# A change to a kernel

A Trainium2 kernel in Tile. Each change is traced through the code before it is run; then its result is given, and at the end why.

## The inputs

From the reference program:

~~~python
D_MODEL = 2048
BATCH = 1
SEQ = 256
DEPTH = 2
N_MIXERS = 2
N_S5_LAYERS = (DEPTH + N_MIXERS - 1) // N_MIXERS
N_ATTN_LAYERS = DEPTH // N_MIXERS
S5_GROUP = 16
S5_GROUPS = D_MODEL // S5_GROUP
S5_STATE = 64
S5_DIRS = 2
S5_DT_MIN = 1e-3
S5_DT_MAX = 1e-1
HEAD_DIM = 64
N_Q_HEADS = D_MODEL // HEAD_DIM
N_KV_HEADS = 4
GQA_GROUP = N_Q_HEADS // N_KV_HEADS
WINDOW = 128
BLOCK = 128
ROPE_THETA = 10000.0
D_FF = 4 * D_MODEL
NORM_EPS = 1e-6
NEG_INF = -1e30
kernel_name = "hybrid_s5_swa_sqrelu_encoder"
~~~

The reference program's inputs, by name, type and shape:

~~~text
x: float32 [1, 256, 2048]
positions: int32 [1, 256]
s5_norm: float32 [1, 2048]
s5_a_re: float32 [1, 2, 128, 64]
s5_a_im: float32 [1, 2, 128, 64]
s5_log_step: float32 [1, 2, 128]
s5_b_re: float32 [1, 2, 128, 64, 16]
s5_b_im: float32 [1, 2, 128, 64, 16]
s5_c_re: float32 [1, 2, 128, 16, 64]
s5_c_im: float32 [1, 2, 128, 16, 64]
s5_d: float32 [1, 2048]
s5_w_glu_a: float32 [1, 2048, 2048]
s5_w_glu_b: float32 [1, 2048, 2048]
attn_norm: float32 [1, 2048]
attn_w_qkv: float32 [1, 2048, 2560]
attn_q_gain: float32 [1, 64]
attn_k_gain: float32 [1, 64]
attn_sink: float32 [1, 32]
attn_w_o: float32 [1, 2048, 2048]
mlp_norm: float32 [2, 2048]
mlp_w_up: float32 [2, 2048, 8192]
mlp_w_down: float32 [2, 8192, 2048]
~~~

## The kernel

This version passes the check below. Parts that the changes do not touch are left out, as marked.

~~~python
import math
from contextlib import ExitStack
import numpy as np
import concourse.bass as bass
import concourse.tile as tile
from concourse import mybir
from concourse.masks import make_identity
F32 = mybir.dt.float32
F32R = mybir.dt.float32r
I32 = mybir.dt.int32
AF = mybir.ActivationFunctionType
ALU = mybir.AluOpType
AX = mybir.AxisListType
P = 128
D = 2048
L = 256
FF = 8192
G = 128
T = 4
NC = L // T
KT = D // P
EPS = 1e-6
KQ = ((0, 1, 2, 3), (0, 1, 2, 3))
NEG = -1e30
HS = ((0, 5, 6, 7, 12, 13, 14, 15, 16), (1, 9, 10, 11, 19, 20, 21, 22, 23))
OT = 0.2
PF, EE, ER = 1, 6, 0.3
SB, SC = 0, 1
EK = {1: 7, 3: 6, 5: 5, 6: 4}
GM, GL, GA, GC = 1, 2, 3, 6
WP = range(9, 33)
QH = ("v", "vv", "vv", "v") + ("vv", "g") * 8
UH = ("vv", "vv", "gggg", "vv", "vv")
OH = ("v",) * 16
class Arena:
    def __init__(self, pool, bounds):
        self.pool, self.live = pool, {}
        self.slots = [[lo, hi, None, None] for lo, hi in zip(bounds, bounds[1:])]
    def get(self, name, shape, dtype=F32, top=False, at=None, lo=0):
        size = -(-int(np.prod(shape)) // 32) * 32
        kind = F32R if dtype == F32R else F32
        fits = []
        for s in self.slots:
            regs = sorted(r for r in self.live.values() if s[0] <= r[0] < s[1])
            if regs and s[2] != kind:
                continue
            end = max(s[0], lo)
            for a, b in regs + [(s[1], s[1])]:
                if at is not None:
                    if end <= at and at + size <= a:
                        fits.append((s, at))
                elif a - end >= size:
                    fits.append((s, a - size if top else end))
                end = max(end, b)
        assert fits and name not in self.live, (name, size, at, self.live)
        s, at = fits[-1 if top else 0]
        if s[2] != kind:
            tag = "slot%d" % s[0]
            s[2], s[3] = kind, self.pool.tile([P, s[1] - s[0]], kind, name=tag, tag=tag)
        self.live[name] = (at, at + size)
        at -= s[0]
        v = s[3][:, at:at + int(np.prod(shape))]
        if dtype != kind:
            v = v.bitcast(dtype)
        if len(shape) > 1:
            ax = "abcdef"[:len(shape)]
            v = v.rearrange("p (%s) -> p %s" % (" ".join(ax), " ".join(ax)), **dict(zip(ax, shape)))
        return v
    def free(self, *names):
        for n in names:
            for k in [k for k in self.live if k == n or k.startswith(n + "#")]:
                del self.live[k]
    def ring(self, name, n, shape, dtype=F32, at=None, lo=0):
        size = -(-int(np.prod(shape)) // 32) * 32
        return Ring([self.get("%s#%d" % (name, i), shape, dtype, at=None if at is None else at + i * size, lo=lo)
                     for i in range(n)])
class Ring:
    def __init__(self, tiles):
        self.tiles, self.i = tiles, -1
    def next(self):
        self.i = (self.i + 1) % len(self.tiles)
        return self.tiles[self.i]
class Scope:
    def __init__(self, ar, name, bufs, lo=0):
        self.ar, self.name, self.bufs, self.rings, self.lo = ar, name, bufs, {}, lo
    def reserve(self, name, n, dtype=F32, bufs=None):
        if name not in self.rings:
            self.rings[name] = self.ar.ring(self.name + "." + name, bufs or self.bufs, [n],
                                            F32R if dtype == F32R else F32, lo=self.lo)
    def tile(self, shape, dtype, name, bufs=None):
        n = int(np.prod(shape[1:]))
        self.reserve(name, n, dtype, bufs)
        t = self.rings[name].next()[:, :n]
        if dtype not in (F32, F32R):
            t = t.bitcast(dtype)
        if len(shape) > 2:
            ax = "abcdef"[:len(shape) - 1]
            t = t.rearrange("p (%s) -> p %s" % (" ".join(ax), " ".join(ax)), **dict(zip(ax, shape[1:])))
        return t
    def close(self):
        for n in self.rings:
            self.ar.free(self.name + "." + n)
def interleave(main, *others):
    others = [[g, r, 0.0] for g, r in others]
    for _ in main:
        for o in list(others):
            o[2] += o[1]
            while o[2] >= 1:
                o[2] -= 1
                if next(o[0], o) is o:
                    others.remove(o)
                    break
    for o in others:
        for _ in o[0]:
            pass
def later(g, n):
    for _ in range(n):
        yield
    yield from g
def steps(g, n):
    for _ in range(n):
        next(g, None)
def early(g, n):
    for _ in range(3 * n):
        yield next(g, None)
def drain(g):
    for _ in g:
        pass
class Kernel:
    def __init__(self, ctx, tc, d):
        self.ctx, self.tc, self.nc, self.d = ctx, tc, tc.nc, d
        nc = tc.nc
        self.const = ctx.enter_context(tc.tile_pool(name="const", bufs=1))
        self.ps = ctx.enter_context(tc.tile_pool(name="ps", bufs=8, space=bass.MemoryType.PSUM))
        self.small = ctx.enter_context(tc.tile_pool(name="small", bufs=2))
        self.ident = self.const.tile([P, P], F32, name="ident")
        make_identity(nc, self.ident)
        self.ones = self.const.tile([P, P], F32, name="ones")
        nc.vector.memset(self.ones, 1.0)
        self.ar = Arena(self.const, [0, 7168, 13312, 15360, 19456, 23552, 31744, 39936, 44032, 48128, 49664, 52224])
    def bank(self):
        return self.ps.tile([P, 512], F32, name="bank")
    def rsqrt_steps(self, y, v, n):
        e = self.nc.vector
        hv = self.small.tile([P, n], F32, name="rs_h")
        t = self.small.tile([P, n], F32, name="rs_t")
        e.tensor_scalar(y.bitcast(I32), v.bitcast(I32), -0.5, 1597463007.0, op0=ALU.mult, op1=ALU.add)
        e.tensor_scalar_mul(hv, v, -0.5)
        for _ in range(3):
            if n == 1:
# ... lines 151 to 157 left out
    def rsqrt(self, y, v, n):
        drain(self.rsqrt_steps(y, v, n))
    def exp_steps(self, out, x, n, pool, r, res=None):
        v = self.nc.vector
        k = pool.tile([P, n], F32, name="ex_k")
        e = pool.tile([P, n], I32, name="ex_e")
        xc = pool.tile([P, n], F32, name="ex_x")
# ... lines 165 to 184 left out
    def sincos_steps(self, s, c, x, n, pool, k=None):
        nc, v = self.nc, self.nc.vector
        k = pool.tile([P, n], F32, name="sc_k") if k is None else k
        r = pool.tile([P, n], F32, name="sc_r")
        h = pool.tile([P, n], F32, name="sc_h")
# ... lines 190 to 211 left out
    def sincos(self, *a):
        drain(self.sincos_steps(*a))
    def cmul(self, e, o, a, b, t):
        e.tensor_mul(t[0], a[0], b[0])
        e.tensor_mul(t[1], a[1], b[1])
        e.tensor_sub(o[0], t[0], t[1])
        e.tensor_mul(t[0], a[0], b[1])
        e.tensor_mul(t[1], a[1], b[0])
        e.tensor_add(o[1], t[0], t[1])
    def s5_setup(self):
        nc, d, ar = self.nc, self.d, self.ar
        v, g, a, pe = nc.vector, nc.gpsimd, nc.scalar, nc.tensor
        prm = ar.get("prm", [3, G], at=45568)
        nc.sync.dma_start(prm, d["prm"])
# ... lines 226 to 241 left out
        rstd = self.small.tile([P, T], F32, name="rstd")
        def norm():
            ss = tp.tile([P, 2, T], F32, name="ss")
            for h in range(2):
                for t in range(T):
                    a.activation(sq[:, :32], xc[:, h, :, t, :], AF.Square, accum_out=ss[:, h, t:t + 1])
                yield
            sps = self.bank()
            for h in range(2):
                pe.matmul(sps[:, :T], lhsT=dd, rhs=ss[:, h], start=(h == 0), stop=(h == 1))
            ms = tp.tile([P, T], F32, name="ms")
            v.tensor_scalar(ms, sps[:, :T], 1.0 / D, EPS, op0=ALU.mult, op1=ALU.add)
            for h in range(2):
                gb = gn[:, h].rearrange("p (g o c) -> p g o c", g=32, o=1).broadcast_to([P, 32, T, 16])
                g.tensor_mul(xc[:, h], xc[:, h], gb)
            self.ms = ms
        def scale(h):
            for t in range(T):
                xb = xc[:, h, :, t, :].rearrange("p g (o c) -> p g o c", o=1).broadcast_to([P, 32, 2, 16])
                o = u2[h].rearrange("p g x (t c) -> p g x t c", t=T)[:, :, :, T - 1 - t, :]
                a.mul(o, xb, rstd[:, t:t + 1])
                yield
        def utrans(h):
            for i in range(0, 32, 4):
                yield
                b = self.bank()
                for j in range(4):
                    pe.transpose(b[:, j * P:(j + 1) * P], u2[h][:, i + j].rearrange("p x c -> p (x c)"), self.ident)
                a.copy(self.u[h][:, i:i + 4].rearrange("p g r c -> p (g r c)"), b)
        def u_scale():
            with self.tc.issue_after(self.evac.ins):
                drain(scale(1))
            ar.free("xc")
        def u_trans(h):
            drain(utrans(h))
            ar.free("u2%d" % h)
        def tables():
            are, aim, lst = prm[:, 0], prm[:, 1], prm[:, 2]
            tb4 = self.bank().rearrange("p (k g) -> p k g", k=4)
            mag, xr, xi, sn, cs = (tp.tile([P, G], F32, name=n) for n in ("mag", "xr", "xi", "sn", "cs"))
            step = tb4[:, 0]
            lam = self.lam = tb.tile([P, 2, 5, G], F32, name="lam")
            t2 = self.t2 = tb.tile([P, 2, 5, G], F32, name="t2")
# ... lines 285 to 294 left out
        def powers():
            lam, t2 = self.lam, self.t2
            for o, x, n in ((2, 1, 1), (3, 1, 2)):
                ov, av = lam[:, :, o:o + n], lam[:, :, x:x + n]
                br, bi = (lam[:, i:i + 1, x + n - 1:x + n].broadcast_to([P, 2, n, G]) for i in range(2))
                tv = t2[:, :, 0:n]
                v.tensor_mul(ov, av, br)
                v.tensor_mul(tv, av, bi)
                v.tensor_sub(ov[:, 0], ov[:, 0], tv[:, 1])
                v.tensor_add(ov[:, 1], ov[:, 1], tv[:, 0])
            H = P // 2
            tab = self.tab
            for lo in (0, H):
                s = slice(lo, lo + H)
                lr = lam[s, 0, 1:T + 1][:, ::-1] if lo else lam[s, 0, 1:T + 1]
                li = lam[s, 1, 1:T + 1][:, ::-1] if lo else lam[s, 1, 1:T + 1]
                a.copy(tab[s, 1], lr)
                v.scalar_tensor_tensor(tab[s, 0], lr, -1.0, li, op0=ALU.mult, op1=ALU.subtract)
                v.tensor_sub(tab[s, 2], li, lr)
            tabp = [self.bank()[:, :n * T * H].rearrange("p (k t g) -> p k t g", k=n, t=T) for n in (2, 1)]
            a.copy(tabp[0], tab[:, :2, :, :H])
            a.copy(tabp[1], tab[:, 2:, :, :H])
            self.tabp = [tabp[0][:, 0], tabp[0][:, 1], tabp[1][:, 0]]
            lb = self.lb = self.bank().rearrange("p (r q g) -> p r q g", r=2, q=2)
            for r, q, i, sg in ((0, 0, 0, 1.0), (0, 1, 1, 1.0), (1, 0, 1, -1.0), (1, 1, 0, 1.0)):
                a.mul(lb[:, r, q], lam[:, i, 4], sg)
# ... lines 321 to 326 left out
        def out_tables():
            H = P // 2
# ... lines 329 to 331 left out
            den, nr = (tp.tile([P, G], F32, name=n) for n in ("step", "mag"))
            f = tb.tile([P, 2, G], F32, name="f")
            g.tensor_mul(t0, are, are)
            g.tensor_mul(t1, aim, aim)
            g.tensor_add(den, t0, t1)
            v.reciprocal(den, den)
            g.tensor_scalar_add(nr, lam[:, 0, 1], -1.0)
            ni = lam[:, 1, 1]
            g.tensor_mul(t0, nr, are)
            g.tensor_mul(t1, ni, aim)
            g.tensor_add(t0, t0, t1)
            g.tensor_mul(f[:, 0], t0, den)
            g.tensor_mul(t0, ni, are)
            g.tensor_mul(t1, nr, aim)
            g.tensor_sub(t0, t0, t1)
            g.tensor_mul(f[:, 1], t0, den)
            yield
            fl = tb.tile([P, 2, T, G], F32, name="fl")
            fb = [f[:, i:i + 1].broadcast_to([P, T, G]) for i in range(2)]
            self.cmul(g, (fl[:, 0], fl[:, 1]), (lam[:, 0, :T], lam[:, 1, :T]), fb, (t2[:, 0, :T], t2[:, 1, :T]))
            yield
# ... lines 353 to 362 left out
    def s5_a(self, h):
        nc, d = self.nc, self.d
        v, g, a, pe = nc.vector, nc.gpsimd, nc.scalar, nc.tensor
        H = P // 2
        e = v if h == 0 else g
        u, tab = self.u[h], self.tab
        def statein(b, pin):
            for i in range(0, 8, 4):
                bk = self.bank()
                for j in range(4):
                    gl = b * 8 + i + j
                    for ri in range(2):
                        for dr in range(2):
                            uu = u[:, gl // 2, gl % 2, :] if dr == 0 else u[:, gl // 2, gl % 2, ::-1]
                            c = (4 * ri + j) * NC
                            pe.matmul(bk[dr * H:(dr + 1) * H, c:c + NC],
                                      lhsT=pin[i // 4][:, j, ri, dr * H:(dr + 1) * H], rhs=uu, start=True, stop=True)
                o = self.states(h, b)[:, :, :, i:i + 4].rearrange("p k r g -> p r g k")
# ... lines 381 to 383 left out
                else:
                    self.evac = a.copy(o, bv)
        prev = None
        for b in range(8):
# ... lines 388 to 393 left out
            for k, src in ((0, bc[:, 1]), (1, bs), (2, bc[:, 0])):
                tb = self.tabp[k][:, :, g0:g0 + 8] if h == 0 else tab[:, k, :, g0:g0 + 8]
                tb = tb.rearrange("p t (g o) -> p g t o", o=1).broadcast_to([P, 8, T, 16])
                sb = src.rearrange("p g (o c) -> p g o c", o=1).broadcast_to([P, 8, T, 16])
                e.tensor_mul(q[:, :, k], tb, sb)
                yield
            pin = [self.r_pin.next(), None]
            for i in range(0, 8, 2):
                if i == 4:
# ... lines 403 to 408 left out
                    pin[1] = self.r_pin.next()
                bk = self.bank()
                for j in range(2):
                    qf = q[:, i + j].rearrange("p k t c -> p (k t c)")
                    for ri in range(2):
                        pe.transpose(bk[:, (2 * j + ri) * P:(2 * j + ri + 1) * P], qf[:, ri * H:ri * H + P], self.ident)
                po = pin[i // 4][:, i % 4:i % 4 + 2].rearrange("p g r c -> p (g r c)")
                if h == 0 and i % 4:
                    v.tensor_copy(po, bk)
                else:
                    self.evac = a.copy(po, bk)
                yield
            prev = (b, pin)
        statein(*prev)
        yield
    def states(self, h, b):
        return self.st[h][:, :, :, b * 8:(b + 1) * 8]
    def s5_scan(self, h):
        v = self.nc.vector
        n, st, t = 64, self.st[h], self.sct
        lb = self.lb[:, :, :, h * n:(h + 1) * n]
        xy = self.bank()[:, :4 * n].rearrange("p (r q g) -> p r q g", r=2, q=2)
        for k in range(1, NC):
            yield v.tensor_mul(xy, lb, st[:, k - 1].rearrange("p r (o g) -> p r o g", o=1).broadcast_to([P, 2, 2, n]))
            yield v.tensor_add(t, xy[:, 0], st[:, k])
            yield v.tensor_add(st[:, k], xy[:, 1], t)
    def s5_expand_steps(self, e, h, b, at):
# ... lines 436 to 439 left out
        E = self.ex[h, b] = self.ar.get("E%d%d" % (h, b), [8, 2 * T, 16], at=at)
        w = self.wt
        for dr in range(2):
            o = E[:, :, T * dr:T * dr + T, :]
            yield
            for k, dst in ((0, o), (1, w)):
                tb = self.ta[:, k, g0:g0 + 8, dr * T:dr * T + T].rearrange("p g (s o) -> p g s o", o=1).broadcast_to([P, 8, T, 16])
                cb = bc[:, k, :, dr, :].rearrange("p g (o c) -> p g o c", o=1).broadcast_to([P, 8, T, 16])
                e.tensor_mul(dst, tb, cb)
            e.tensor_add(o, o, w)
    def s5_expand(self, *a):
        drain(self.s5_expand_steps(*a))
    def s5_kern(self, h, b, at=None):
# ... lines 453 to 456 left out
        E = self.ex[h, b]
        if (h, m) not in self.tp:
            self.tp[h, m] = self.ar.get("tp%d%d" % (h, m), [16, 64], at=at)
        bk = self.bank()
        o = bk.rearrange("p (g t c) -> p g t c", g=8, t=T)
        w = bz[:, :544]
        sk = bz[:, 544:672].rearrange("p (g c) -> p g c", g=8)
        def mm(q, g, t, lhsT, rhs, start=False, stop=False):
            self.km = nc.tensor.matmul(o[q * 32:(q + 1) * 32, g, t], lhsT=lhsT, rhs=rhs, start=start, stop=stop, skip_group_check=True)
# ... lines 466 to 481 left out
        x = b % 2 * 8
        self.kev = nc.scalar.copy(self.tp[h, m][:, x:x + 8].rearrange("p g c -> p (g c)"), bk)
    def s5_shift(self, h, b, eng):
        a = self.nc.scalar
        H = P // 2
        so = self.so[h, b] = self.r_so.next()
        sv = self.states(h, b).rearrange("p k r g -> p g r k")
        for ri, cp in ((0, a.copy), (1, eng)):
            s = slice(ri * H, (ri + 1) * H)
            cp(so[s, :, 0, 1:NC], sv[0:H, :, ri, 0:NC - 1])
            cp(so[s, :, 1, 0:NC - 1], sv[H:P, :, ri, 0:NC - 1][:, :, ::-1])
    def s5_inner(self, h, m):
        H = P // 2
        y = self.ybk[h, m] = self.bank()
        u, tp = self.u[h], self.tp[h, m]
        for x in range(2):
            for j in range(8):
                c = (x * 4 + j // 2) * 64
                self.nc.tensor.matmul(y[j % 2 * H:(j % 2 + 1) * H, c:c + 64], lhsT=u[:, m * 8 + x * 4 + j // 2, j % 2, :], rhs=tp[:, x * 8 + j],
                                      start=(x == 0 and j < 2), stop=False, skip_group_check=True)
        self.ar.free("tp%d%d" % (h, m))
    def s5_out(self, h, b):
        pe = self.nc.tensor
        H = P // 2
        E, so, y = self.ex[h, b], self.so[h, b], self.ybk[h, b // 2]
        for j in range(0, 8, 2):
            c = ((b % 2) * 4 + j // 2) * 64
            for n in range(2):
                for r in range(2):
                    self.om = pe.matmul(y[r * H:(r + 1) * H, c:c + 64], lhsT=so[:, j + r, n, :], rhs=E[:, j + r, n * T:(n + 1) * T, :], start=False,
                              stop=(n == 1), skip_group_check=True)
        self.ar.free("E%d%d" % (h, b))
# ... lines 514 to 517 left out
    def s5_ztrans(self, h, kq):
        z = self.zt[h, kq]
        bk = self.bank()
        for t in range(T):
            self.nc.tensor.transpose(bk[:, t * P:(t + 1) * P], z[:, t], self.ident)
        bv = bk.rearrange("p (t r c) -> p r t c", t=T, r=2)
        o = [self.z[h][:, kq, :, i].rearrange("p r (t c) -> p r t c", t=T) for i in range(2)]
        self.nc.scalar.copy(o[0], bv)
        self.nc.vector.tensor_sub(o[1], bv, o[0].bitcast(F32))
    def wload(self):
        if self.wsrc:
# ... lines 529 to 536 left out
            for i, e in enumerate(how):
                c = slice(i * m, (i + 1) * m)
                self.nc.scalar.copy(hi[:, c], raw[:, c])
                (self.nc.gpsimd if e == "g" else self.nc.vector).tensor_sub(lo[:, c], raw[:, c], hi[:, c].bitcast(F32))
            self.wq.append((hi, lo))
    def wring(self, n):
        ar = self.ar
        ar.free("wraw", "whi", "wlo")
        at = ((9216, 10240), (13312, 14336, 15360), (16384, 17408, 18432)) if n < D else \
            ((19456, 21504), (7168, 9216, 11264), (13312, 15360, 17408))
        self.wr = [Ring([ar.get("%s#%d" % (m, o), [n], dt, at=o) for o in a])
                   for m, dt, a in zip(("wraw", "whi", "wlo"), (F32, F32R, F32R), at)]
    def wnext(self, ahead=1):
        while len(self.wq) < 1 + ahead and self.wsrc and not (self.wq and self.wsrc[0] is None):
            self.wload()
        return self.wq.pop(0)
    def mm3(self, out, xh, xl, wh, wl, first, last):
        pe = self.nc.tensor
        pe.matmul(out, lhsT=xh, rhs=wh, start=first, stop=False)
        pe.matmul(out, lhsT=xl, rhs=wh, start=False, stop=False)
        pe.matmul(out, lhsT=xh, rhs=wl, start=False, stop=last)
    def norm_begin(self, n):
        self.gain_src = self.d["gains"][n]
        self.act = self.ar.get("act", [KT, 2, L], F32R, at=23552)
        self.ss = self.small.tile([P, 2, 4], F32, name="ss")
    def norm_gain(self, cb):
        gain = self.tmp.tile([P, 512], F32, name="gain")
        self.nc.sync.dma_start(gain, self.gain_src[:, cb * 512:(cb + 1) * 512])
        return gain
    def norm_pre(self, cb, tt, gain, hg):
        nc = self.nc
        r = self.resid[:, tt, cb * 512:(cb + 1) * 512]
        nc.gpsimd.tensor_mul(hg, r, gain)
        sq = self.tmp.tile([P, 512], F32, name="sq")
        nc.scalar.activation(sq, r, AF.Square, accum_out=self.ss[:, tt, cb:cb + 1])
    def norm_post(self, cb, tt, hg):
        nc = self.nc
        bk = self.bank()
        for j in range(4):
            nc.tensor.transpose(bk[:, j * P:(j + 1) * P], hg[:, j * P:(j + 1) * P], self.ident)
        o = self.act[:, cb * 4:(cb + 1) * 4, :, tt * P:(tt + 1) * P]
        bv = bk.rearrange("p (k c) -> p k c", k=4)
        self.posted = (nc.scalar.copy(o[:, :, 0], bv), nc.vector.tensor_sub(o[:, :, 1], bv, o[:, :, 0].bitcast(F32)))
    def norm_end(self, tt):
        nc = self.nc
        if tt == 0:
            self.rstd = self.small.tile([P, 2], F32, name="rstd")
        ms = self.small.tile([P, 1], F32, name="ms")
        nc.vector.reduce_sum(ms, self.ss[:, tt, :], axis=AX.X)
        nc.vector.tensor_scalar(ms, ms, 1.0 / D, EPS, op0=ALU.mult, op1=ALU.add)
        self.rsqrt(self.rstd[:, tt:tt + 1], ms, 1)
    def rstd_row(self, rb):
        nc = self.nc
        bk = self.bank()
        for tt in range(2):
            dg = self.small.tile([P, P], F32, name="dg")
            nc.vector.tensor_scalar_mul(dg, self.ident, self.rstd[:, tt:tt + 1])
            nc.tensor.matmul(bk[:, tt * P:(tt + 1) * P], lhsT=self.ones, rhs=dg, start=True, stop=True)
        nc.vector.tensor_copy(rb, bk[:, :L])
    def zk(self, kt):
        return self.z[kt // 8][:, KQ[kt // 8][(kt % 8) // 2], kt % 2]
    def glu_mm(self, bk, kts):
        n = 1
        for i, kt in enumerate(kts):
            if i % n == 0:
                wh, wl = self.wnext()
                n = wh.shape[1] // 1024
                wh, wl = (w.rearrange("p (n x c) -> p n x c", n=n, x=2) for w in (wh, wl))
            for tt in range(2):
                xh, xl = (self.zk(kt)[:, j, tt * P:(tt + 1) * P] for j in range(2))
                for x in range(2):
                    self.mm3(bk[tt][x], xh, xl, wh[:, i % n, x], wl[:, i % n, x], kt == kts[0], kt == kts[-1])
            yield
    def glu_banks(self):
        return [[self.bank() for _ in range(2)] for _ in range(2)]
    def glu_early(self):
        self.part = {}
        for cb in (1, 2, 3, 0):
            bk = self.glu_banks()
            if cb:
                yield from self.glu_mm(bk, range(8))
                gp = self.part[cb] = self.ar.get("gp#%d" % cb, [2, 2, 512], lo=31744)
                for tt in range(2):
                    for x in range(2):
                        self.nc.scalar.copy(gp[:, tt, x], bk[tt][x])
            else:
                self.bk0 = bk
# ... lines 624 to 628 left out
    def glu_post(self, cb, bk):
# ... lines 630 to 633 left out
        for tt in range(2):
# ... lines 635 to 640 left out
            sg = self.tmp.tile([P, 512], F32, name="sq")
            nc.scalar.activation(sg, yb, AF.Sigmoid)
            y = self.tmp.tile([P, 512], F32, name="hg")
# ... lines 644 to 648 left out
        for tt in range(2):
            self.norm_post(cb, tt, hg[tt])
            yield
    def glu_rest(self):
        post = None
        for cb in range(4):
            bk = self.glu_banks() if cb else self.bk0
            mm = self.glu_mm(bk, range(8, KT)) if cb else self.mm0
            if post is None:
                drain(mm)
            else:
                next(mm)
                interleave(mm, (post, 0.7))
            post = self.glu_post(cb, bk)
        return post
    def mlp(self, nxt, fin):
        nc, ar = self.nc, self.ar
        pe = nc.tensor
        last = nxt is None
        pool = Scope(ar, "ml", 2, 48128)
        rb = pool.tile([P, L], F32, name="rb", bufs=1)
        hTs = [ar.get("hT#%d" % i, [n, L], at=o) for i, (n, o) in enumerate(((32, 31744), (16, 39936), (16, 44032)))]
        def hT(kt):
            return hTs[0][:, kt] if kt < 32 else hTs[kt // 16 - 1][:, kt % 16]
        act = self.act
        def up_mm(bk, wh, wl, kts):
            for kt in kts:
                pe.matmul(bk, lhsT=wh[:, kt], rhs=act[:, kt].rearrange("p x c -> p (x c)"), start=(kt == 0), stop=False)
                pe.matmul(bk[:, :L], lhsT=wl[:, kt], rhs=act[:, kt, 0], start=False, stop=(kt == KT - 1))
        def up_post(fb, bk):
            t = pool.tile([P, L], F32, name="up_t")
            nc.scalar.copy(t, bk[:, L:])
            s = pool.tile([P, L], F32, name="up_s")
            nc.vector.tensor_add(s, bk[:, :L], t)
            nc.vector.scalar_tensor_tensor(s, s, 0.0, rb, op0=ALU.max, op1=ALU.mult)
            nc.scalar.activation(hT(fb), s, AF.Square)
        def wup():
            return (w.rearrange("p (k c) -> p k c", k=KT) for w in self.wnext())
# ... lines 687 to 689 left out
        for fb in range(2):
            wh, wl = wup()
            bk = self.bank()
            up_mm(bk, wh, wl, range(12))
            early.append((bk, wh, wl))
            next(fin)
        drain(fin)
        for tt in range(2):
# ... lines 698 to 704 left out
        for fb in range(2, FF // P):
            wh, wl = wup()
            bk = self.bank()
            up_mm(bk, wh, wl, range(KT))
            if post:
                up_post(*post)
            post = (fb, bk)
        NK = FF // P
        def split(kt):
            hh = pool.tile([P, L], F32R, name="hh", bufs=3)
            hl = pool.tile([P, L], F32R, name="hl", bufs=3)
            nc.scalar.copy(hh, hT(kt))
            nc.vector.tensor_sub(hl, hT(kt), hh.bitcast(F32))
            return hh, hl
        def down(kt, tt, hh, hl, wh, wl, cbs=range(4)):
            ts = slice(tt * P, (tt + 1) * P)
            for x, w in ((hh, wh), (hl, wh), (hh, wl)):
                for cb in cbs:
                    pe.matmul(bks[tt][cb], lhsT=x[:, ts], rhs=w[:, cb * 512:(cb + 1) * 512],
                              start=(kt == 0 and w is wh and x is hh), stop=(kt == NK - 1 and w is wl))
        nx = split(0)
        w0 = self.wnext()
        up_post(*post)
        ar.free("act")
        bks = [[self.bank() for _ in range(4)] for _ in range(2)]
        pend = []
        for kt in range(NK):
# ... lines 732 to 745 left out
        ar.free("hT")
        if not last:
            self.norm_begin(nxt)
        def end(tt, cb):
            cs = slice(cb * 512, (cb + 1) * 512)
            gain = None if last else gains[:, cs]
            nc.vector.tensor_add(self.resid[:, tt, cs], self.resid[:, tt, cs], bks[tt][cb])
            if last:
                nc.sync.dma_start(self.d["out"][:, tt, cs], self.resid[:, tt, cs])
            else:
                self.norm_pre(cb, tt, gain, hx[:, tt, cb])
                if cb == 3:
                    self.norm_end(tt)
        def post(tt):
            for cb in range(4):
                self.norm_post(cb, tt, hx[:, tt, cb])
                yield
        for tt in range(2):
            n = 0 if last else len(pend) - 1
            for p in pend[:n]:
                down(p[0], tt, *p[1:])
            for cb in range(4):
                for p in pend[n:]:
                    down(p[0], tt, *p[1:], cbs=(cb,))
                end(tt, cb)
        pool.close()
        if not last:
            drain(post(0))
            return post(1)
    def attn(self, fin):
        pool = Scope(self.ar, "at", 2, 39936)
        fin = self.attn_(pool, fin)
        pool.close()
        self.ar.free("aT")
        return fin
    def attn_setup(self, pool):
        nc, d, v = self.nc, self.d, self.nc.vector
        pos = pool.tile([P, 2], I32, name="pos", bufs=1)
        fr = pool.tile([P, 32], F32, name="fr", bufs=1)
        gq = pool.tile([P, 2, 64], F32, name="gq", bufs=1)
        self.bias = pool.tile([P, 2, L], F32, name="bias", bufs=1)
        self.sink = pool.tile([P, 32], F32, name="sink", bufs=1)
        for t, n in ((pos, "pos"), (fr, "freq"), (gq, "qkg"), (self.bias, "band"), (self.sink, "sink")):
            nc.gpsimd.dma_start(t, d[n])
        pf = pool.tile([P, 2], F32, name="pf", bufs=1)
        v.tensor_copy(pf, pos)
        self.ropeA = pool.tile([P, 2, 2, 64], F32, name="ropeA", bufs=1)
        self.ropeB = pool.tile([P, 2, 2, 64], F32, name="ropeB", bufs=1)
        ang = pool.tile([P, 2, 32], F32, name="ang", bufs=1)
        sn = pool.tile([P, 64], F32, name="sn", bufs=1)
        cs = pool.tile([P, 64], F32, name="cs", bufs=1)
        for tt in range(2):
            v.tensor_scalar_mul(ang[:, tt], fr, pf[:, tt:tt + 1])
        self.sincos(sn, cs, ang.rearrange("p t f -> p (t f)"), 64, pool)
        for x in range(2):
            for tt in range(2):
                s, c = sn[:, tt * 32:(tt + 1) * 32], cs[:, tt * 32:(tt + 1) * 32]
                v.tensor_mul(self.ropeA[:, x, tt, :32], c, gq[:, x, :32])
                v.tensor_mul(self.ropeA[:, x, tt, 32:], c, gq[:, x, 32:])
                v.scalar_tensor_tensor(self.ropeB[:, x, tt, :32], s, -1.0, gq[:, x, 32:], op0=ALU.mult, op1=ALU.mult)
                v.tensor_mul(self.ropeB[:, x, tt, 32:], s, gq[:, x, :32])
    def rope(self, pool, src, n, x, tt):
        v = self.nc.vector
        t1 = pool.tile([P, n, 2, 32], F32, name="rp_a") if n == 8 else self.tmp.tile([P, n, 2, 32], F32, name="gain")
        t2 = pool.tile([P, n, 2, 32], F32, name="rp_b", bufs=1) if n == 8 else self.tmp.tile([P, n, 2, 32], F32, name="sq")
        sv = src.rearrange("p (n s c) -> p n s c", n=n, s=2)
        A = self.ropeA[:, x, tt].rearrange("p (o s c) -> p o s c", o=1, s=2).broadcast_to([P, n, 2, 32])
        B = self.ropeB[:, x, tt].rearrange("p (o s c) -> p o s c", o=1, s=2).broadcast_to([P, n, 2, 32])
        v.tensor_mul(t1, sv, A)
        v.tensor_mul(t2, sv[:, :, ::-1], B)
        self.nc.gpsimd.tensor_add(t1, t1, t2)
        return t1.rearrange("p n s c -> p (n s c)")
    def head_r(self, pool, src, n, tt, scale, name):
        nc, v = self.nc, self.nc.vector
        sq = self.tmp.tile([P, 512], F32, name="sq")
        nc.scalar.activation(sq[:, :n * 64], src, AF.Square, scale=self.rstd[:, tt:tt + 1])
        ms = self.small.tile([P, n], F32, name="hms")
        v.reduce_sum(ms, sq[:, :n * 64].rearrange("p (n c) -> p n c", n=n), axis=AX.X)
        v.tensor_scalar(ms, ms, 1.0 / 64, EPS, op0=ALU.mult, op1=ALU.add)
        r = pool.tile([P, n], F32, name=name)
        self.rsqrt(r, ms, n)
        v.tensor_scalar(r, r, self.rstd[:, tt:tt + 1], scale, op0=ALU.mult, op1=ALU.mult)
        return r
    def attn_head(self, pool, g, banks):
        nc, v, a, pe = self.nc, self.nc.vector, self.nc.scalar, self.nc.tensor
        kT, vt = self.kT, self.vt
        def stages(tt):
            s = {}
            def rot():
                s["r"] = self.head_r(pool, banks[tt], 8, tt, 0.125, "r8")
                s["q"] = self.rope(pool, banks[tt], 8, 0, tt)
            def turn():
                bk = self.bank()
                for j in range(4):
                    pe.transpose(bk[:, j * P:(j + 1) * P], s["q"][:, j * P:(j + 1) * P], self.ident)
                s["qT"] = pool.tile([P, 4, P], F32, name="qT")
                a.copy(s["qT"].rearrange("p h c -> p (h c)"), bk)
                s["sm"] = pool.tile([P, 8, L], F32, name="sm")
                s["mx"] = self.small.tile([P, 8], F32, name="mx")
            def scores(hq):
                bks = [self.bank() for _ in range(2)]
                for i in range(2):
                    for j in range(2):
                        c = slice(j * 64, (j + 1) * 64)
                        pe.matmul(bks[j][:, i * L:(i + 1) * L], lhsT=s["qT"][c, 2 * hq + i], rhs=kT[c, g], start=True, stop=True)
                for i in range(2):
                    for j in range(2):
                        h = 2 * (2 * hq + i) + j
                        v.tensor_tensor_reduce(out=s["sm"][:, h], in0=bks[j][:, i * L:(i + 1) * L], in1=self.bias[:, tt],
                                               scale=1.0, scalar=-3.0e38, op0=ALU.add, op1=ALU.max, accum_out=s["mx"][:, h:h + 1])
            def soft():
                mx, sm = s["mx"], s["sm"]
                snk = self.sink[:, g * 8:(g + 1) * 8]
                nm = self.small.tile([P, 8], F32, name="nm")
                es = self.small.tile([P, 8], F32, name="es")
                den = self.small.tile([P, 8], F32, name="den")
                v.tensor_mul(mx, mx, s["r"])
                v.tensor_max(mx, mx, snk)
                v.tensor_scalar_mul(nm, mx, -1.0)
                v.tensor_add(es, snk, nm)
                a.activation(es, es, AF.Exp)
                for h in range(8):
                    a.activation(sm[:, h], sm[:, h], AF.Exp, scale=s["r"][:, h:h + 1], bias=nm[:, h:h + 1], accum_out=den[:, h:h + 1])
                v.tensor_add(den, den, es)
                v.reciprocal(den, den)
                for h in range(8):
                    v.tensor_scalar_mul(sm[:, h], sm[:, h], den[:, h:h + 1])
            def flip(hp):
                bk = self.bank()
                for j in range(2):
                    for kt in range(2):
                        pe.transpose(bk[:, (2 * j + kt) * P:(2 * j + kt + 1) * P], s["sm"][:, 2 * hp + j, kt * P:(kt + 1) * P], self.ident)
                pT = s["pT", hp] = pool.tile([P, 2, 2, P], F32, name="pT")
                a.copy(pT.rearrange("p a b c -> p (a b c)"), bk)
            def mix(hp):
                if hp == 0:
                    s["ob"] = self.bank()
                for j in range(2):
                    for kt in range(2):
                        pe.matmul(s["ob"][j * 64:(j + 1) * 64, hp * P:(hp + 1) * P], lhsT=vt[:, kt, g * 64:(g + 1) * 64],
                                  rhs=s["pT", hp][:, j, kt], start=(kt == 0), stop=(kt == 1))
                if hp == 3:
                    o = self.aT[:, g * 4:(g + 1) * 4, :, tt * P:(tt + 1) * P]
                    ov = s["ob"].rearrange("p (h c) -> p h c", h=4)
                    a.copy(o[:, :, 0], ov)
                    v.tensor_sub(o[:, :, 1], ov, o[:, :, 0].bitcast(F32))
            return [rot, turn, lambda: scores(0), lambda: (scores(1), soft()),
                    lambda: (flip(0), flip(1)), lambda: (mix(0), flip(2)), lambda: (mix(1), flip(3)), lambda: mix(2), lambda: mix(3)]
        return stages(0), stages(1)
    def proj(self, x, bk, kts, k0, kn):
        for kg in kts:
            wh, wl = (w.rearrange("p (k c) -> p k c", k=4) for w in self.wnext())
            for k in range(4):
                self.proj_tile(x, bk, kg, wh, wl, (0, 1), k0, kn, (k,))
                yield
    def proj_tile(self, x, bk, kg, wh, wl, tts, k0, kn, ks=range(4)):
        for k in ks:
            kt = kg * 4 + k
            for tt in tts:
                xh, xl = (x[:, kt, i, tt * P:(tt + 1) * P] for i in range(2))
                self.mm3(bk[tt], xh, xl, wh[:, k], wl[:, k], kt == k0, kt == kn)
    def attn_(self, pool, fin):
        nc, v, a, pe = self.nc, self.nc.vector, self.nc.scalar, self.nc.tensor
        pool.reserve("sm", 8 * L)
        self.attn_setup(pool)
        self.kT = pool.tile([P, 4, L], F32, name="kT", bufs=1)
        self.vt = pool.tile([P, 2, L], F32, name="vt", bufs=1)
        bk = [self.bank() for _ in range(2)]
        kw = []
        posted = self.posted
        for kg in range(3):
            with self.tc.issue_after(posted[0].ins), self.tc.issue_after(posted[1].ins):
                wh, wl = (w.rearrange("p (k c) -> p k c", k=4) for w in self.wnext(1 if kg < 2 else 0))
            kw.append((wh, wl))
            self.proj_tile(self.act, bk, kg, wh, wl, (0,), 0, KT - 1)
            if kg < 2:
                next(fin)
                next(fin)
        drain(fin)
        self.ar.free("hx", "hg")
        self.aT = self.ar.get("aT", [KT, 2, L], F32R, at=31744)
        for kg in range(3):
            self.proj_tile(self.act, bk, kg, *kw[kg], (1,), 0, KT - 1)
            if kg == 0:
                self.wload()
        drain(self.proj(self.act, bk, (3,), 0, KT - 1))
        kr = []
        for tt in range(2):
            kb = bk[tt][:, :L]
            r = self.head_r(pool, kb, 4, tt, 1.0, "rk")
            kn = self.tmp.tile([P, 4, 64], F32, name="hg")
            v.tensor_mul(kn, kb.rearrange("p (n c) -> p n c", n=4), r.rearrange("p (n o) -> p n o", o=1).broadcast_to([P, 4, 64]))
            a.mul(self.vt[:, tt], bk[tt][:, L:], self.rstd[:, tt:tt + 1])
            k4 = self.rope(pool, kn.rearrange("p n c -> p (n c)"), 4, 1, tt)
            kd = pool.tile([P, 4, 2, 64], F32, name="pT")
            for i in range(2):
                nc.gpsimd.tensor_copy(kd[:, :, i], k4.rearrange("p (n c) -> p n c", n=4))
            kr.append(kd)
        def keys(tt):
            b = self.bank()
            for j in range(4):
                pe.transpose(b[:, j * P:(j + 1) * P], kr[tt][:, j].rearrange("p a c -> p (a c)"), self.ident)
            a.copy(self.kT[:, :, tt * P:(tt + 1) * P], b.rearrange("p (g c) -> p g c", g=4))
        ob = {}
        def mains():
            for g in range(4):
                bk = [self.bank() for _ in range(2)]
                yield from self.proj(self.act, bk, range(4), 0, KT - 1)
                st[g] = self.attn_head(pool, g, bk)
            for cb in range(2):
                ob[cb] = [self.bank() for _ in range(2)]
            for cb in range(2):
                yield from self.proj(self.aT, ob[cb], range(3), 0, KT - 1)
        st = {}
        for i, _ in enumerate(mains()):
            if i in (1, 2):
                keys(i - 1)
            for tt in range(2):
                for k, at in enumerate(HS[tt]):
                    g, r = divmod(i - 16 - at, 16)
                    if r == 0 and 0 <= g < 4:
                        st[g][tt][k]()
        self.ar.free("act")
        self.norm_begin(2)
        def fin(cb):
            gain = self.norm_gain(cb)
            hg = []
            for tt in range(2):
                cs = slice(cb * 512, (cb + 1) * 512)
                v.tensor_add(self.resid[:, tt, cs], self.resid[:, tt, cs], ob[cb][tt])
                hg.append(self.tmp.tile([P, 512], F32, name="hg"))
                self.norm_pre(cb, tt, gain, hg[tt])
                yield
            for tt in range(2):
                self.norm_post(cb, tt, hg[tt])
                yield
        def fins(*cbs):
            for cb in cbs:
                yield from fin(cb)
        for cb in range(2):
            drain(self.proj(self.aT, ob[cb], (3,), 0, KT - 1))
        for cb in range(2, 4):
            ob[cb] = [self.bank() for _ in range(2)]
            interleave(self.proj(self.aT, ob[cb], range(4), 0, KT - 1), (fins(0, 1) if cb == 2 else fins(2), 0.15))
        return fins(3)
    def run(self):
        nc, d, ar = self.nc, self.d, self.ar
        self.wq = []
        self.whow = {**{163 - j: h for j, h in enumerate(QH)}, **{143 - j: h for j, h in enumerate(OH)}, **{291 - j: h for j, h in enumerate(UH)}}
        self.wsrc = ([d["wge"][c, k] for c in (1, 2, 3, 0) for k in range(KT // 2)] + [None] + [d["wgl"][c, k] for c in range(4) for k in range(KT // 4)]
                     + [d["wup"][0, b] for b in range(64)] + [d["wdn"][0, b] for b in range(64)]
                     + [d["wqkv"][c, k] for c in range(5) for k in range(4)]
                     + [d["wo"][c, k] for c in range(2) for k in range(3)] + [d["wo"][c, 3] for c in range(2)]
                     + [d["wo"][c, k] for c in range(2, 4) for k in range(4)]
                     + [d["wup"][1, b] for b in range(64)] + [d["wdn"][1, b] for b in range(64)])
        v, g = nc.vector, nc.gpsimd
        out_tables, u_scale, tmps = self.s5_setup()
        self.ex, self.tp, self.so, self.zt, self.ybk = {}, {}, {}, {}, {}
        self.r_q = ar.ring("q", 2, [8, 3, T, 16], at=4096)
        self.r_pin = ar.ring("pin", 3, [4, 2, P], at=7168)
        self.r_bca = ar.ring("bca", 2, [2, 8, 16], at=11264)
        self.r_bs = ar.ring("bs", 2, [8, 16], at=11776)
        self.r_bc = Ring([ar.get("bc#%d" % at, [2, 8, 2, 16], at=at) for at in (51712, 12032)])
        self.sct = ar.get("y", [2, 64], at=48192)
        self.wt = ar.get("wt", [8, T, 16], at=48320)
        self.st = []
        interleave(self.s5_a(0), (out_tables(), OT))
        u_scale()
        for t in tmps:
            t.close()
        ar.free("prm")
        self.r_bz = Ring([ar.get("bz#%d" % at, [672], at=at) for at in (12544, 48832, 45568, 46240, 46912)])
        order = range(8)
# ... lines 1019 to 1021 left out
        def expand(h, *bs):
            for b in bs:
                yield from self.s5_expand_steps(g, h, b, (at1 if h else at0)[b])
        q = [self.s5_scan(0)]
        def ekern(h, *bs):
            for b in bs:
                yield from expand(h, b)
                self.s5_kern(h, b, att[h][b // 2])
                if b in (1, 3):
                    self.s5_inner(0, b // 2)
                yield
# ... lines 1033 to 1042 left out
        def sc(n):
            steps(q[1], 3 * n)
# ... lines 1045 to 1080 left out
        def glu(n, m=GM):
            for _ in range(n):
                next(ge, None)
                sc(m)
# ... lines 1085 to 1117 left out
DD = np.ascontiguousarray(np.tile(np.eye(H2, dtype=np.float32), (2, 2)))
IREP = np.concatenate([np.zeros((P, 16), np.float32), np.tile(np.eye(16, dtype=np.float32), (8, 1)), np.zeros((P, 16), np.float32)], axis=1)
GPERM = (np.arange(2)[:, None, None] * 64 + np.arange(2)[None, None, :] * 32 + np.arange(32)[None, :, None]).reshape(-1)
def lay_s5(x, s5_norm, s5_a_re, s5_a_im, s5_log_step, s5_b_re, s5_b_im, s5_c_re, s5_c_im, s5_d, **_):
    c = np.ascontiguousarray
    def gp(t):
        return t[:, GPERM].transpose(0, 2, 1).reshape(P, G)
    lst = np.broadcast_to(s5_log_step[0][:, :, None], (2, G, H2))
    prm = np.stack([gp(s5_a_re[0]), gp(s5_a_im[0]), gp(lst)], axis=1)
    B = [t[0][:, GPERM] for t in (s5_b_re, s5_b_im)]
    C = [t[0][:, GPERM] for t in (s5_c_re, s5_c_im)]
# ... lines 1129 to 1143 left out
def lay_dense(x, positions, s5_w_glu_a, s5_w_glu_b, attn_norm, attn_w_qkv, attn_q_gain, attn_k_gain,
# ... lines 1145 to 1148 left out
    r["pos"] = c(positions[0][TOK].reshape(2, P).T)
    r["freq"] = c(np.broadcast_to(FREQ, (P, 32)))
    r["qkg"] = c(np.broadcast_to(np.stack([attn_q_gain[0], attn_k_gain[0]]), (P, 2, 64)))
    r["band"] = BAND
    r["sink"] = c(np.broadcast_to(attn_sink[0], (P, 32)))
    r["gains"] = c(np.broadcast_to(np.stack([mlp_norm[0], attn_norm[0], mlp_norm[1]])[:, None], (3, P, D)))
    def blocks(w, k):
        w = w.reshape(KT // k, k, P, -1, 512).transpose(3, 0, 2, 1, 4)
        return w
# ... lines 1158 to 1168 left out
TOK = 4 * (np.arange(L) % NC) + np.arange(L) // NC
FREQ = (np.float32(10000.0) ** (-np.arange(32, dtype=np.float32) * np.float32(2.0) / np.float32(64))).astype(np.float32)
BAND = np.ascontiguousarray(
    np.where(np.abs(TOK[:, None] - TOK[None, :]) <= 128, 0.0, NEG).astype(np.float32).reshape(2, P, L).transpose(1, 0, 2))
def kernel(**inputs):
# ... lines 1174 to 1178 left out
    d = {k: nc.dram_tensor("in_" + k, t.shape, mybir.dt.from_np(t.dtype), kind="ExternalInput").ap()
         for k, t in arrays.items()}
    d["out"] = nc.dram_tensor("out", (P, 2, D), F32, kind="ExternalOutput").ap()
# ... lines 1182 to 1189 left out
~~~

## The check

Each version is built for the chip and then run in the instruction-level simulator with its race detector on. The run must end, and the outputs must be finite and agree with the reference within bounds. A version can fail by a data race, a semaphore race, a deadlock, NaN or inf, wrong values, a read of memory that it has not written, or a refusal by the build. The simulator fills memory that was never written with NaN and refuses most reads of bytes that still belong to an earlier tile. Tile gives a tile its slot at its first write; tiles of one tag take their slots in the order in which the code first writes them, while other ready work may be reordered; a deadlock over slots is found when the kernel is built.

## Change 1, to the kernel above

~~~diff
--- before.py
+++ after.py
@@ -22,7 +22,7 @@
 EPS = 1e-6
 KQ = ((0, 1, 2, 3), (0, 1, 2, 3))
 NEG = -1e30
-HS = ((0, 5, 6, 7, 12, 13, 14, 15, 16), (1, 9, 10, 11, 19, 20, 21, 22, 23))
+HS = ((0, 5, 6, 7, 11, 12, 13, 14, 15, 17), (1, 9, 10, 11, 18, 19, 20, 21, 22, 23))
 OT = 0.2
 PF, EE, ER = 1, 6, 0.3
 SB, SC = 0, 1
@@ -868,8 +868,7 @@
                     a.activation(sm[:, h], sm[:, h], AF.Exp, scale=s["r"][:, h:h + 1], bias=nm[:, h:h + 1], accum_out=den[:, h:h + 1])
                 v.tensor_add(den, den, es)
                 v.reciprocal(den, den)
-                for h in range(8):
-                    v.tensor_scalar_mul(sm[:, h], sm[:, h], den[:, h:h + 1])
+                s["den"] = den
             def flip(hp):
                 bk = self.bank()
                 for j in range(2):
@@ -881,16 +880,24 @@
                 if hp == 0:
                     s["ob"] = self.bank()
                 for j in range(2):
+                    h = 2 * hp + j
                     for kt in range(2):
-                        pe.matmul(s["ob"][j * 64:(j + 1) * 64, hp * P:(hp + 1) * P], lhsT=vt[:, kt, g * 64:(g + 1) * 64],
-                                  rhs=s["pT", hp][:, j, kt], start=(kt == 0), stop=(kt == 1))
+                        pe.matmul(s["ob"][:, h * 64:(h + 1) * 64], lhsT=s["pT", hp][:, j, kt], rhs=vt[:, kt, g * 64:(g + 1) * 64],
+                                  start=(kt == 0), stop=(kt == 1))
                 if hp == 3:
-                    o = self.aT[:, g * 4:(g + 1) * 4, :, tt * P:(tt + 1) * P]
-                    ov = s["ob"].rearrange("p (h c) -> p h c", h=4)
-                    a.copy(o[:, :, 0], ov)
-                    v.tensor_sub(o[:, :, 1], ov, o[:, :, 0].bitcast(F32))
+                    s["o"] = pool.tile([P, 8, 64], F32, name="o")
+                    v.tensor_mul(s["o"], s["ob"].rearrange("p (h c) -> p h c", h=8),
+                                 s["den"].rearrange("p (h o) -> p h o", o=1).broadcast_to([P, 8, 64]))
+            def back():
+                bk = self.bank()
+                for j in range(4):
+                    pe.transpose(bk[:, j * P:(j + 1) * P], s["o"][:, 2 * j:2 * j + 2].rearrange("p h c -> p (h c)"), self.ident)
+                o = self.aT[:, g * 4:(g + 1) * 4, :, tt * P:(tt + 1) * P]
+                ov = bk.rearrange("p (h c) -> p h c", h=4)
+                a.copy(o[:, :, 0], ov)
+                v.tensor_sub(o[:, :, 1], ov, o[:, :, 0].bitcast(F32))
             return [rot, turn, lambda: scores(0), lambda: (scores(1), soft()),
-                    lambda: (flip(0), flip(1)), lambda: (mix(0), flip(2)), lambda: (mix(1), flip(3)), lambda: mix(2), lambda: mix(3)]
+                    lambda: (flip(0), flip(1)), lambda: (mix(0), flip(2)), lambda: (mix(1), flip(3)), lambda: mix(2), lambda: mix(3), back]
         return stages(0), stages(1)
     def proj(self, x, bk, kts, k0, kn):
         for kg in kts:
~~~

### Trace

1. The diff, hunk by hunk.
 - `HS`: each tuple grows from 9 to 10 offsets. The tt0 flips and mixes move from 12..16 to 11..15, with a new 17. The tt1 ones move from 19..23 to 18..22, with a new 23.
 - `soft()`: the eight in-place scalings of `sm` are removed, and `s["den"] = den` is kept (tag `den`, `small`, bufs 2).
 - `mix`: operands swap. The output is `ob[:, h*64:(h+1)*64]`, `lhsT` is `pT`, `rhs` is `vt`.
 - `hp == 3`: a new `pool.tile([P, 8, 64], F32, name="o")` is written by a VectorE multiply of `ob` with broadcast `den`.
 - `back()`: one PSUM bank, four transposes of `s["o"]`, then the old `aT` copy and subtract. It is appended to the stage list.

2. Stage indexing. The list now has rot, turn, scores0, scores1+soft, flip01, mix0/flip2, mix1/flip3, mix2, mix3, back. That is 10 entries against 10 offsets, so `st[g][tt][k]` stays in range. `mains()` yields 4·16 = 64 times and then 2·12 = 24 times, so i runs 0..87. First trip: g=0 tt0 rot at i=16, its `back` at 33. Last trip: g=3 tt1 `back` at 16+48+23 = 87, which is the last i. No stage is dropped.

3. Is `aT` read before `back` writes it? `proj(self.aT, ob[0], range(3))` reads group kg for i = 64+4·kg onward. For kg=2 the first read is emitted on the way to i=72. Group 2 tt1 is written at 16+32+23 = 71, and tt0 at 65. Group 3 is written at 81 and 87, and kg=3 is read only after the loop. All writes precede their reads in code order, so Tile sees them as true dependencies.

4. Does `den` survive? It is written in soft at offset 7 (tt0) or 11 (tt1), and read at 15 or 22. The order of first writes is g tt0 at 7, g tt1 at 11, g+1 tt0 at 23, g+1 tt1 at 27. The third needs the first slot, last read at 15; the fourth needs the second, last read at 22. Two slots suffice, with no wait on later code.

5. Rings at Python level, where a too early `next()` would overwrite data.
 - `pT` (2): tt0 takes it at 11, 11, 12, 13 with mix reads 12..15. At 12, `mix(0)` precedes `flip(2)`; at 13, `mix(1)` precedes `flip(3)`. tt1 uses 18..22, and the next tt0 begins at 27. No overlap.
 - `sm` (2): taken at 5, 9, 21, 25; last flips at 13 and 20. Free in time.
 - `o` (2): written 15, 22, 31; read 17, 23. Free in time.

6. Is there room for `o`? Its ring asks for 2·512 columns at or above 39936, first at i=31. The slots are A 4096, B 4096, C 1536, D 2560, 12288 columns in all.
 - `sm`: 2·2048 fills A.
 - Into B: pos 32, fr 32, gq 128, bias 512, sink 32, pf 32, ropeA 256, ropeB 256, ang, sn, cs 192, total 1472. `sc_k`, `sc_r`, `sc_h` at 2·64 each make 1856. `kT` gives 2880, `vt` 3392, `rk` 3456.
 - `pT#0` takes B to 3968. `pT#1` goes to C 0..512. `r8` takes B to 4032.
 - `rp_a` takes C 512..1536. `rp_b` takes D 0..512, and `qT` D 512..1536.
 - `o` takes D 1536..2560: an exact fit.
 In bytes, 12224·4 = 48896 of 49152. Part of `sincos_steps` is left out; a further tile there would break the fit, but its printed head names three tiles and no printed line adds another.

7. Could something else still occupy D? In the first `mlp`, `rb`, `up_t`, `up_s` take 256+512+512 = 1280 of C as F32, and `hh`, `hl` need 1536 F32R columns. `if regs and s[2] != kind: continue` sends those to D, which therefore holds no F32 region then. `pool.close()` frees them. `hx` and `hg` are allocated in unseen lines and released before `aT` takes 31744..39936; nothing printed puts them in D. On the printed lines the assertion in `get` holds.

8. Operands of the new matmul. `pT[:, j, kt]` is [128 keys, 128 queries] and `vt[:, kt, g*64:...]` is [128 keys, 64], both F32 in SBUF from partition 0. The result is [128 queries, 64], 256 bytes inside one bank. h = 2·hp+j runs 0..7, covering columns 0..511 once.

9. Does a `start` in the shared bank spoil another head? The Trainium skill's PSUM page says `first_mm` clears the bits over the bank's written quadrants, not data, and harms only a group still open there. Here each head's kt=0 start is followed by its kt=1 stop before the next head begins, and matmuls start and complete in program order. Head 0's finished sum stays when head 1 starts. Between `mix(0)` and `mix(1)`, flips and projections write other banks. No group is left open.

10. New VectorE multiply: one PSUM input (`ob`) and one SBUF input (`den`), F32 SBUF output, shapes [128,8,64] throughout. The skill's limit of one PSUM tensor input per VectorE instruction is met. All 512 columns of `o` are written before `back` reads them. `den` is reciprocated in `soft`, so the factor is 1/den, and queries are on partitions in both operands. Scaling after the linear sum over keys gives the same quotient.

11. Layout after `back`. Transposing heads 2j and 2j+1 puts row (head parity)·64+c, column query, in block j. The old code put head 2·hp+j at rows j·64+c in block hp. They match, so `aT` and the `wo` order are unchanged. The copy and subtract are on one Tile-tracked bank, ordered through `o[:, :, 0]`.

12. PSUM slots. Running projection: 2 banks. `ob`: 1, tt0 over 12..15 and tt1 over 19..22, never both. `back`, turn and flip use transient banks, and scores needs 2. In the tail the output banks are 4, giving 4+1+2 = 7. At i=64 and 65 two output banks, up to two of g=3's and one for `back` make 5. Eight is not exceeded, so no cycle arises.

13. The removed block: eight `sm` scalings stood between Exp and the flips. The flips now depend on the Exp writes directly, which Tile tracks. The unnormalised values are at most 1 since `mx` is subtracted, so nothing overflows.

14. Weighing. Nothing found fails. The riskiest access is the `o` ring, closed by D having exactly 1024 columns left after `qT`; the unseen part of `sincos_steps` is the remaining doubt, and would show as a build refusal. The forecast is a pass.

Verdict before the run: it passes the check (chance of passing: 87 in 100).

### Result

The version passed the check.

## Why change 1 passed

A near version read memory that it had not written, or went out of bounds:

~~~text
RuntimeError: Attempt to read data for sbuf tensor slot31744_9283 (id: 49) accessed memory that's potentially conflicting with
  - slot31744_302 (line 59, 
~~~

From that version to this one:

~~~diff
--- before.py
+++ after.py
@@ -23,5 +23,5 @@
 KQ = ((0, 1, 2, 3), (0, 1, 2, 3))
 NEG = -1e30
-HS = ((0, 5, 6, 7, 11, 12, 13, 14, 15, 17), (1, 9, 10, 11, 18, 19, 20, 21, 22, 24))
+HS = ((0, 5, 6, 7, 11, 12, 13, 14, 15, 17), (1, 9, 10, 11, 18, 19, 20, 21, 22, 23))
 OT = 0.2
 PF, EE, ER = 1, 6, 0.3
~~~

The risky place is the last offset of each `HS` tuple, which times `back`, the only writer of `aT`. `mains()` yields 4·16 + 2·12 = 88 times, so `i` runs 0 to 87. `g, r = divmod(i - 16 - at, 16)` runs a stage at i = 16 + 16g + at. With 23, tt1's `back` for g=2 falls at 71 and for g=3 at 87, the last trip. The generator emits a trip's matmuls before the loop body runs, and `proj(self.aT, ob[cb], range(3), ...)` first reads group 2 on the way to 72. Group 3 is read only after the loop. Every write therefore comes first, by one trip for group 2.

The near version had 24. Group 2's `back` moves to 72, after that trip's matmul has read kt=8, and group 3's moves to 88, which never comes. Both leave part of `aT` unwritten when read.

Its message names `slot31744`; `aT` is placed `at=31744` and its 8192 columns fill that slot. The other party, `slot31744_302`, is an earlier tile of the same slot. Group 2 is likely the pair reported, being read first; the cut message does not name the group. The deciding rule, that the simulator refuses most reads of bytes that still belong to an earlier tile, these matmul reads among them, comes from the check and the message.

The trace in hindsight. The forecast was right. Step 2 decided it (88 trips, last `back` at i = 87, nothing dropped), with step 3 (group 2 written at 71, read on the way to 72). Step 14 ranked the `o` ring as riskiest, while the near version's run points at the offset that steps 2 and 3 had closed. The pass settles the doubt in steps 6 and 7, which rested on left-out lines of `sincos_steps` and on the unseen placement of `hx` and `hg`: the ring found its 1024 columns and the build accepted the kernel. Behaviour on the chip was not run.

To carry over. When a stage is added to an offset table driven by a loop counter, compute the last trip each stage lands on, and compare it with the counter's final value and with the trip whose generator step first reads its output.
